# A change to a kernel

A Trainium2 kernel in Tile. Each change is traced through the code before it is run; then its result is given, and at the end why.

## The inputs

From the reference program:

~~~python
D_MODEL = 1024
BATCH = 1
SEQ = 1024
DEPTH = 1
CHUNK = 64
Q_BLOCK = 128
D_A = D_MODEL // 2
HEAD_A = 64
H_A = D_A // HEAD_A
DECAY_RANK = 64
AAA_RANK = 64
D_B = D_MODEL // 2
HEAD_B = 64
H_B = D_B // HEAD_B
RWKV_COLS = 4 * D_A + DECAY_RANK + AAA_RANK
FOX_COLS = 4 * D_B + H_B
GATE_COLS = 2 * D_MODEL
IN_COLS = RWKV_COLS + FOX_COLS + GATE_COLS
RMS_EPS = 1e-6
LNX_EPS = 64e-5
kernel_name = 'hybrid_rwkv7_fox_gated_block'
_first_inputs = setup_inputs
_narrow_inputs = setup_inputs
~~~

The reference program's inputs, by name, type and shape:

~~~text
x: float32 [1, 1024, 1024]
norm_g: float32 [1, 1024]
w_in: float32 [1, 1024, 6280]
shift_mu: float32 [1, 2176]
w_lora_up: float32 [1, 64, 512]
w0: float32 [1, 512]
a_lora_up: float32 [1, 64, 512]
a0: float32 [1, 512]
k_k: float32 [1, 512]
k_a: float32 [1, 512]
r_k: float32 [1, 8, 64]
lnx_w: float32 [1, 512]
lnx_b: float32 [1, 512]
f_bias: float32 [1, 8]
q_norm_g: float32 [1, 64]
k_norm_g: float32 [1, 64]
w_out_a: float32 [1, 512, 1024]
w_out_b: float32 [1, 512, 1024]
w_out: float32 [1, 1024, 1024]
final_norm_g: float32 [1024]
~~~

## The kernel

This version passes the check below. Parts that the changes do not touch are left out, as marked.

~~~python
# ... lines 1 to 5 stand in the diff
from concourse._compat import with_exitstack
from concourse.masks import make_identity
F32 = mybir.dt.float32
F32R = mybir.dt.float32r
I32 = mybir.dt.int32
AF = mybir.ActivationFunctionType
ALU = mybir.AluOpType
AX = mybir.AxisListType
PSUM = bass.MemoryType.PSUM
P = 128
S = 1024
D = 1024
KD = D // P
DA = 512
NP = DA // P
C = 64
NCH = S // C
HALF = 512
RMS_EPS = 1e-6
LNX_EPS = 64e-5
KAPPA = math.exp(-0.5)
COL_WD = 1536
COL_RGATE = 1664
COL_FQ = 2176
COL_FK = COL_FQ + 512
COL_FV = COL_FQ + 1024
COL_FGATE = COL_FQ + 1536
# ... lines 33 to 45 stand in the diff
    nc.vector.tensor_scalar(
        y.bitcast(I32), t.bitcast(I32), -1.0, float(0x5F3759DF), op0=ALU.mult, op1=ALU.add
    )
    for _ in range(3):
        nc.vector.tensor_mul(t, y, y)
        nc.vector.scalar_tensor_tensor(t, t, -0.5, x, op0=ALU.mult, op1=ALU.mult)
        nc.vector.scalar_tensor_tensor(y, t, 1.5, y, op0=ALU.add, op1=ALU.mult)
@with_exitstack
def kernel_body(
    ctx: ExitStack,
    tc: tile.TileContext,
    x, norm_g, w_in, shift_mu, w_lora_up, w0, a_lora_up, a0, k_k, k_a, r_k,
    lnx_w, lnx_b, f_bias, q_norm_g, k_norm_g, w_out_a, w_out_b, w_out, final_norm_g,
    out,
):
    nc = tc.nc
    x2 = x[0]
    w_in2 = w_in[0]
    cpool = ctx.enter_context(tc.tile_pool(name="cpool", bufs=1))
    wpool = ctx.enter_context(tc.tile_pool(name="wpool", bufs=2))
# ... lines 66 to 78 stand in the diff
    def add_rows(name, src):
        nonlocal n_rows
        n = src.shape[0]
        off[name] = n_rows
        nc.scalar.dma_start(rows[n_rows : n_rows + n, : src.shape[1]], src)
        n_rows += n
    def by128(v):
        return v.rearrange("(a b) -> a b", b=P)
    add_rows("g", by128(norm_g[0]))
    add_rows("mu", by128(shift_mu[0]))
    add_rows("w0", by128(w0[0]))
    add_rows("a0", by128(a0[0]))
    add_rows("kk", by128(k_k[0]))
    add_rows("ka", by128(k_a[0]))
    add_rows("lnb", by128(lnx_b[0]))
    add_rows("rk", r_k[0].rearrange("(a b) c -> a (b c)", b=2))
    for name, g in (("qg", q_norm_g), ("kg", k_norm_g)):
        off[name] = n_rows
        for h in range(2):
            nc.scalar.dma_start(rows[n_rows : n_rows + 1, 64 * h : 64 * h + 64], g)
        n_rows += 1
    col = cpool.tile([P, P], F32, tag="col", name="col")
# ... lines 101 to 118 stand in the diff
    derive("hw0", cs("w0", 0, 4), 0.5, 0.0, 4)
    derive("ha0", cs("a0", 0, 4), 0.5, 0.0, 4)
    derive("nkk", cs("kk", 0, 4), -1.0, 0.0, 4)
    derive("hkk", cs("kk", 0, 4), 0.5, 0.0, 4)
    derive("hka", cs("ka", 0, 4), 0.5, 0.0, 4)
    derive("oka", cs("ka", 0, 4), -0.5, 1.0, 4)
    gqk = cpool.tile([P, 1], F32, tag="gqk", name="gqk")
    nc.vector.scalar_tensor_tensor(gqk, cs("qg"), 0.125, cs("kg"), op0=ALU.mult, op1=ALU.mult)
    hctx = ctx.enter_context(ExitStack())
    hpool = hctx.enter_context(tc.tile_pool(name="hpool", bufs=1, side="right"))
    hTH = hpool.tile([P, KD, S], F32R, tag="hTH", name="hTH")
    hTL = hpool.tile([P, KD, S], F32R, tag="hTL", name="hTL")
    with tc.tile_pool(name="xpool", bufs=2) as xpool:
        for n in range(2):
            xts, dgs = [], []
            for j in range(4):
                t0 = n * HALF + j * P
# ... lines 136 to 141 left out
                nc.vector.tensor_scalar(
                    ss[:, 1:2], ss[:, 0:1], 1.0 / D, RMS_EPS, op0=ALU.mult, op1=ALU.add
                )
                rsqrt_newton(nc, ss[:, 2:3], ss[:, 1:2], ss[:, 3:4])
                dg = xpool.tile([P, P], F32, tag="dg", name=f"dg{n}_{j}", bufs=8)
                nc.vector.tensor_scalar(dg, ident, ss[:, 2:3], None, op0=ALU.mult)
                xts.append(xt)
                dgs.append(dg)
            for k in range(KD):
                ph = ps_pj(f"ph{n}_{k}")
                for j in range(4):
                    nc.tensor.matmul(
                        ph[:, j * P : (j + 1) * P], xts[j][:, k * P : (k + 1) * P], dgs[j],
                        start=True, stop=True,
                    )
                hs = slice(n * HALF, (n + 1) * HALF)
                nc.scalar.activation(hTH[:, k, hs], ph, AF.Copy, scale=cs("g", k))
# ... lines 159 to 169 stand in the diff
    def project(ps, wH, wL, rH, rL, n, nk=KD):
        ts_ = slice(n * HALF, (n + 1) * HALF)
        for k in range(nk):
            nc.tensor.matmul(ps, wH[:, k, :], rH[:, k, ts_], start=(k == 0), stop=False)
            nc.tensor.matmul(ps, wH[:, k, :], rL[:, k, ts_], start=False, stop=False)
            nc.tensor.matmul(ps, wL[:, k, :], rH[:, k, ts_], start=False, stop=(k == nk - 1))
    yab = dp.tile([8, P, S], F32, tag="yab", name="yab", bufs=1)
    gab = dp.tile([24, P, S], F32, tag="gab", name="gab", bufs=1)
# ... lines 178 to 192 stand in the diff
                o[:, 1:], ps[:, : HALF - 1], mu, t1[:, 1:], op0=ALU.mult, op1=ALU.add
# ... lines 194 to 200 stand in the diff
    zcol = cpool.tile([P, 1], F32, tag="zcol", name="zcol")
    nc.vector.memset(zcol, 0.0)
    ones2 = cpool.tile([P, 2], F32, tag="ones2", name="ones2")
    nc.vector.memset(ones2, 0.0)
    nc.vector.memset(ones2[0:64, 0:1], 1.0)
    nc.vector.memset(ones2[64:128, 1:2], 1.0)
    def gate_tile(j):
        def new(n):
            return opool.tile([P, HALF], F32, tag="gt", name=f"gt{j}_{n}", bufs=1)
        def store(n, t):
# ... lines 211 to 226 stand in the diff
            if j >= 20:
                nc.vector.scalar_tensor_tensor(t, t, 1.0, ps, op0=ALU.add, op1=ALU.mult)
# ... lines 229 to 237 stand in the diff
        mixpool.append(rp)
        lora = rp.tile([P, DA], F32, tag="lora", name="lora")
        nc.scalar.dma_start(lora[0:64, :], w_lora_up[0])
        nc.scalar.dma_start(lora[64:128, :], a_lora_up[0])
        lnw = rp.tile([P, DA], F32, tag="lnw", name="lnw")
        nc.scalar.dma_start(lnw, lnx_w.broadcast_to([P, DA]))
        rkb = rp.tile([P, NP, 2], F32, tag="rkb", name="rkb")
        for p in range(NP):
            nc.vector.tensor_scalar(rkb[:, p, :], ones2, cs("rk", p), None, op0=ALU.mult)
        mask = rp.tile([P, P], F32, tag="mask", name="mask")
        nc.gpsimd.memset(mask, 1.0)
        for h in range(2):
            for j in range(2):
                mm = mask[64 * h : 64 * h + 64, 64 * j : 64 * j + 64]
                nc.gpsimd.affine_select(
                    mm, mm, pattern=[[1, 64]], compare_op=ALU.is_gt if j == 0 else ALU.is_ge,
                    fill=0.0, base=0, channel_multiplier=-1,
# ... lines 255 to 262 left out
        def ew(name):
            return rp.tile([P, UC * (C + 1)], F32, tag="ew", name=name, bufs=EWB)
        def yw(name):
            return rp.tile([P, HALF], F32, tag="yw", name=name, bufs=YWB)
# ... lines 267 to 272 left out
        def bc(t, n, m):
            return t.unsqueeze(2).broadcast_to([P, n, m])
        def proj_rkv(p):
            out_ = {}
            for key, ct in (("k", 4 + p), ("r", p), ("v", 8 + p)):
                out_[key] = [
                    rp.tile([P, HALF], F32, tag=f"{key}x", name=f"{key}x{p}_{n}", bufs=XB) for n in range(2)
                ]
                mix(ct, lambda n, k=key: out_[k][n], f"{key}{p}")
            return out_
        def unit_prep(p, n, x_):
# ... lines 284 to 291 left out
            th = lora_tanh(A, dc("hw0", p), f"th{u}")
# ... lines 293 to 303 left out
            WC = rp.tile([P, UC], F32, tag="WC", name=f"WC{u}", bufs=2)
# ... lines 305 to 307 left out
            pss = ps_misc(f"pss{u}")
# ... lines 309 to 317 left out
            AR = rp.tile([P, UC, P], F32, tag="AR", name=f"AR{u}", bufs=2)
            BK = rp.tile([P, UC, P], F32, tag="BK", name=f"BK{u}")
            Q = rp.tile([P, 2, UC, P], F32, tag="Q", name=f"Q{u}", bufs=2)
            BKt = rp.tile([P, UC, 2, C], F32, tag="BKt", name=f"BKt{u}", bufs=2)
            SV = rp.tile([P, UC, 2, C], F32, tag="SV", name=f"SV{u}", bufs=2)
            TK = rp.tile([P, UC, 2, C], F32, tag="TK", name=f"TK{u}", bufs=2)
# ... lines 324 to 347 left out
            pv = ps_misc(f"pv{u}")
# ... lines 349 to 351 left out
            for e, src in ((0, A), (1, B)):
                nc.scalar.copy(SVv[B, :, e, :], pv[src].rearrange("p (b i) -> p b i", i=P))
            nc.vector.tensor_mul(ch(bV), ch(pv), bc(bon, 8, C))
            for g in range(2):
                pb = ps_misc(f"pb{u}_{g}")
                for j in range(4):
                    nc.tensor.transpose(pb[:, j * P : (j + 1) * P], BK[:, 4 * g + j, :], ident)
                nc.scalar.copy(BKt[:, 4 * g : 4 * g + 4].rearrange("p c h i -> p (c h i)"), pb)
            for h, q in ((0, A), (1, B)):
                for g in range(2):
                    psc = ps_misc(f"psc{u}_{g}_{h}")
                    for j in range(4):
                        c = 4 * g + j
                        nc.tensor.matmul(
                            psc[:, j * P : (j + 1) * P], BK[q, c, :], AR[q, c, :], start=True, stop=True
                        )
                    nc.vector.tensor_mul(
                        Q[:, h, 4 * g : 4 * g + 4, :], psc.rearrange("p (c t) -> p c t", t=P),
                        mask.unsqueeze(1).broadcast_to([P, 4, P]),
# ... lines 371 to 378 stand in the diff
                nc.sync.dma_start(
                    ld[i].transpose([1, 0, 2]), Qf[HB * i : HB * i + HB, :, HB * i : HB * i + HB]
# ... lines 381 to 413 stand in the diff
                        TKg[HB * i : HB * i + HB, h, :, HB * i : HB * i + HB],
# ... lines 415 to 421 stand in the diff
                    nc.tensor.matmul(
# ... lines 423 to 429 stand in the diff
                    nc.tensor.matmul(
                        pz[q1, g * HB : (g + 1) * HB], TW[q2, g, :], TK[q2, c, h, HB : 2 * HB], start=True, stop=True
# ... lines 432 to 465 stand in the diff
                    )
                nc.vector.tensor_copy(SV[A, c].rearrange("p h i -> p (h i)"), px[A, P : 2 * P])
                if gc < NCH - 1:
                    for h, q in ((0, A), (1, B)):
# ... lines 470 to 497 stand in the diff
            nc.vector.tensor_scalar(var, var, 1.0 / C, LNX_EPS, op0=ALU.mult, op1=ALU.add)
            rsqrt_newton(nc, rstd, var, tmp4)
            yv8 = yv.rearrange("p b h i -> p (b h) i")
            nc.vector.tensor_mul(yv8, yv8, bc(rstd, 8, C))
            yv4 = yv.rearrange("p b h i -> p b (h i)")
# ... lines 503 to 573 stand in the diff
            nc.vector.tensor_scalar(az, lff, -1.0, None, op0=ALU.mult)
            nc.vector.tensor_tensor(az, az, lff, op=ALU.min)
            nc.scalar.activation(az, az, AF.Exp)
            nc.scalar.activation(az, az, AF.Ln, bias=1.0)
            nc.vector.scalar_tensor_tensor(lff, lff, 0.0, az, op0=ALU.min, op1=ALU.subtract)
            tri = fp.tile([P, QB], F32, tag="acc", name="tri", bufs=1)
            nc.gpsimd.memset(tri, 1.0)
            nc.gpsimd.affine_select(
                tri[:, :P], tri[:, :P], pattern=[[1, P]], compare_op=ALU.is_ge, fill=0.0, base=0,
                channel_multiplier=-1,
            )
# ... lines 585 to 591 stand in the diff
            nc.vector.scalar_tensor_tensor(
                ncum.rearrange("p b h -> p (b h)"), pcs[:, 0:64], -1.0, run.rearrange("p b h -> p (b h)"),
                op0=ALU.mult, op1=ALU.subtract,
            )
        def project_qk(p):
# ... lines 597 to 604 stand in the diff
                sq = fp.tile([P, HALF], F32, tag="sq", name=name)
                nc.scalar.activation(sq, ps, AF.Square)
                for b in range(4):
                    o = o0 + 2 * (4 * n + b)
                    nc.tensor.matmul(pss[:, o : o + 2], sq[:, b * P : (b + 1) * P], ones2, start=True, stop=True)
            wH, wL = load_w(w_in2[:, COL_FK + p * P : COL_FK + (p + 1) * P], KD, f"fk{p}")
            for n in range(2):
                ps = ps_pj(f"pfk{p}_{n}")
                project(ps, wH, wL, hTH, hTL, n)
                for h, q in ((0, A), (1, B)):
                    nc.scalar.copy(KA[q, h, HS[n]], ps[q])
                    nc.vector.tensor_sub(KL[q, HS[n]], ps[q], KA[q, h, HS[n]])
                squares(ps, 16, n, f"fsk{p}_{n}")
            KAf = KA.bitcast(F32)
# ... lines 619 to 648 stand in the diff
                sums = fp.tile([P, QB], F32, tag="sums", name=f"sums{p}_{qb}", bufs=1)
                pos = []
                for h, q, qo in ((0, A, B), (1, B, A)):
                    hd = 2 * p + h
                    u = f"{p}_{qb}_{h}"
                    Sx = fp.tile([P, 8, QB], F32, tag="S", name=f"S{u}", bufs=2)[:, :nb, :]
                    for kg in range(nb // 2):
                        psS = ps_misc(f"psS{u}_{kg}")
                        for j in range(2):
                            kb = 2 * kg + j
                            ks = slice(kb * P, (kb + 1) * P)
                            o = psS[:, j * QB : (j + 1) * QB]
                            nc.tensor.matmul(o, KA[:, h, ks], QA[:, h, qs], start=True, stop=False)
                            nc.tensor.matmul(o, KL[q, ks], QA[q, h, qs], start=False, stop=True)
                            if j == 0:
                                nc.scalar.activation(
                                    Sx[:, kb, :], o, AF.Identity, bias=ncum[:, kb, hd : hd + 1],
                                    scale=sk[:, kb, h : h + 1],
                                )
                            else:
                                nc.vector.tensor_scalar(
                                    Sx[:, kb, :], o, sk[:, kb, h : h + 1], ncum[:, kb, hd : hd + 1],
                                    op0=ALU.mult, op1=ALU.add,
                                )
                            if kg == qb:
                                w = P if j == 0 else QB
                                nc.gpsimd.affine_select(
                                    Sx[:, kb, :w], Sx[:, kb, :w], pattern=[[1, w]], compare_op=ALU.is_ge,
                                    fill=-1e30, base=-P * j, channel_multiplier=-1,
                                )
                    acc = fp.tile([P, QB], F32, tag="acc", name=f"acc{u}", bufs=1)
# ... lines 680 to 686 stand in the diff
                        nc.vector.tensor_sub(sv, sv, mx.unsqueeze(1).broadcast_to([P, 2, QB]))
                        nc.scalar.activation(sv, sv, AF.Exp)
                        PH = fp.tile([P, 2, QB], F32R, tag="PH", name=f"PH{u}_{kg}", bufs=2)
                        PL = fp.tile([P, 2, QB], F32R, tag="PL", name=f"PL{u}_{kg}", bufs=2)
                        nc.scalar.copy(PH, sv)
# ... lines 692 to 716 stand in the diff
    mL = mp.tile([P, KD, S], F32R, tag="mL", name="mL")
    def load_wo(pool, i):
        oH = pool.tile([P, KD, HALF], F32R, tag="woH", name=f"woH{i}")
        oL = pool.tile([P, KD, HALF], F32R, tag="woL", name=f"woL{i}")
        for k in range(KD):
            t = pool.tile([P, HALF], F32, tag="wot", name=f"wot{i}_{k}", bufs=2)
            nc.sync.dma_start(t, w_out[0][k * P : (k + 1) * P, i * HALF : (i + 1) * HALF])
            nc.scalar.copy(oH[:, k, :], t)
            nc.gpsimd.tensor_sub(oL[:, k, :], t, oH[:, k, :])
        return oH, oL
    with tc.tile_pool(name="yp", bufs=1, reuse_waits="tile") as yp:
        yH = yp.tile([P, 8, S], F32R, tag="yH", name="yH")
        yL = yp.tile([P, 8, S], F32R, tag="yL", name="yL")
        for j in range(8):
            for n in range(2):
                t = yp.tile([P, HALF], F32, tag="yt", name=f"yt{j}_{n}", bufs=2)
                g = yp.tile([P, HALF], F32, tag="yg", name=f"yg{j}_{n}", bufs=2)
# ... lines 734 to 738 left out
        for c in range(KD):
# ... lines 740 to 742 left out
            for n in range(2):
                m = []
                for j, (wH, wL) in enumerate((wa_, wb_)):
                    g = yp.tile([P, HALF], F32, tag="tg", name=f"tg{c}_{n}_{j}", bufs=3)
                    nc.sync.dma_start(g, gab[8 * j + c, :, HS[n]])
                    ps = ps_pj(f"pm{c}_{n}_{j}")
# ... lines 749 to 757 left out
    zp = ctx.enter_context(tc.tile_pool(name="zp", bufs=1, reuse_waits="tile"))
# ... lines 759 to 763 left out
    for i, (oH, oL) in enumerate((wo0, wo1)):
        cols = slice(i * HALF, (i + 1) * HALF)
        for b in range(8):
            bs = slice(b * P, (b + 1) * P)
            xt = zp.tile([P, HALF], F32, tag="xz", name=f"xz{i}_{b}", bufs=2)
            nc.sync.dma_start(xt, x2[bs, cols])
            ps = ps_pj(f"pz{i}_{b}")
# ... lines 771 to 793 left out
def kernel(**inputs):
# ... lines 795 to 801 left out
    for name in _INS:
        a = _np.ascontiguousarray(inputs[name])
        arrays[f"in_{name}_dram"] = a
        args.append(nc.dram_tensor(f"in_{name}_dram", a.shape, _mybir.dt.from_np(a.dtype), kind="ExternalInput").ap())
    for i, (shape, dtype) in enumerate(_OUTS):
        dt = _mybir.dt.from_np(_np.dtype(dtype))
        args.append(nc.dram_tensor(f"out_{i}_dram", shape, dt, kind="ExternalOutput").ap())
# ... lines 809 to 812 left out
~~~

## The check

Each version is built for the chip and then run in the instruction-level simulator with its race detector on. The run must end, and the outputs must be finite and agree with the reference within bounds. A version can fail by a data race, a semaphore race, a deadlock, NaN or inf, wrong values, a read of memory that it has not written, or a refusal by the build. The simulator fills memory that was never written with NaN and refuses most reads of bytes that still belong to an earlier tile. Tile gives a tile its slot at its first write; tiles of one tag take their slots in the order in which the code first writes them, while other ready work may be reordered; a deadlock over slots is found when the kernel is built. The race detector takes semaphore waits and drains, with what follows from them, as order. Queue order serves between TensorE's matmuls and transposes, except in the row-tile case below; on another engine it does not order a compute instruction's write after an earlier compute instruction's read, whatever the distance. It also counts as data races, when nothing orders them, two engines on one PSUM bank and 32-partition quadrant, reads included; two matmuls from different row tiles of one tiling mode into one bank and quadrant; and two Pool instructions in which different Q7 cores both read or both write the same 16 partitions, the cores being counted from each operand's start partition. A wait on an engine's compute instruction covers its earlier compute instructions. Most reads of SBUF or PSUM bytes last written under another tensor's name are refused, padding included.

## Change 1, to the kernel above

~~~diff
--- before.py
+++ after.py
@@ -1,5 +1,5 @@
 import math
-from contextlib import ExitStack
+from contextlib import ExitStack, contextmanager
 import concourse.bass as bass
 import concourse.tile as tile
 from concourse import bass_isa, mybir
@@ -33,13 +33,17 @@
 COL_FF = COL_FQ + 2048
 COL_GA = 4232
 COL_GB = 5256
-EWB = 7
+PJB = 2
+FB = 1
+EWB = 5
 YWB = 2
 XB = 2
 KLB = 1
-QNB = 2
+QNB = 1
 QKFIRST = False
-RFILL = [4, 5, 5, 4]
+LATER = 1000000
+T1B = 1
+RFILL = 14
 FFILL = [1, 2, 2, 1]
 def rsqrt_newton(nc, y, x, t):
     nc.vector.tensor_scalar(t.bitcast(I32), x.bitcast(I32), 1, None, op0=ALU.arith_shift_right)
@@ -66,13 +70,20 @@
     opool = ctx.enter_context(tc.tile_pool(name="opool", bufs=1))
     dp = ctx.enter_context(tc.tile_pool(name="dp", bufs=2, space=bass.MemoryType.DRAM))
     pp = ctx.enter_context(tc.tile_pool(name="pp", bufs=1, space=PSUM))
-    def ps_pj(name):
-        return pp.tile([P, HALF], F32, tag="pj", name=name, bufs=3)
-    def ps_misc(name):
-        return pp.tile([P, HALF], F32, tag="misc", name=name, bufs=2)
+    def ps_pj(name, tag="pj"):
+        return pp.tile([P, HALF], F32, tag=tag, name=name, bufs=PJB if tag == "pj" else 1)
+    def ps_misc(name, tag="misc"):
+        return pp.tile([P, HALF], F32, tag=tag, name=name, bufs=2 if tag == "misc" else 1)
+    @contextmanager
+    def order(offset):
+        tc.cur_priority += offset
+        yield
+        tc.cur_priority -= offset
     ident = cpool.tile([P, P], F32, tag="ident", name="ident")
     make_identity(nc, ident)
-    rows = cpool.tile([P, P], F32, tag="rows", name="rows")
+    rctx = ctx.enter_context(ExitStack())
+    rpool = rctx.enter_context(tc.tile_pool(name="rpool", bufs=1, side="right"))
+    rows = rpool.tile([P, P], F32, tag="rows", name="rows")
     nc.vector.memset(rows, 0.0)
     off = {}
     n_rows = 0
@@ -101,18 +112,18 @@
     pc = ps_misc("pc")
     nc.tensor.transpose(pc[:, :P], rows, ident)
     nc.vector.tensor_copy(col, pc[:, :P])
+    rctx.close()
     def cs(name, j=0, n=1):
         return col[:, off[name] + j : off[name] + j + n]
-    dcol = cpool.tile([P, 64], F32, tag="dcol", name="dcol")
     doff = {}
-    n_d = 0
+    n_d = n_rows
     def derive(name, src, m, a, n):
         nonlocal n_d
         doff[name] = n_d
-        nc.vector.tensor_scalar(dcol[:, n_d : n_d + n], src, m, a, op0=ALU.mult, op1=ALU.add)
+        nc.vector.tensor_scalar(col[:, n_d : n_d + n], src, m, a, op0=ALU.mult, op1=ALU.add)
         n_d += n
     def dc(name, j=0):
-        return dcol[:, doff[name] + j : doff[name] + j + 1]
+        return col[:, doff[name] + j : doff[name] + j + 1]
     derive("om", cs("mu", 0, 17), -1.0, 1.0, 17)
     derive("gmu", cs("mu", 13, 4), 0.5, 0.0, 4)
     derive("gom", cs("mu", 13, 4), -0.5, 0.5, 4)
@@ -159,11 +170,13 @@
                 nc.vector.scalar_tensor_tensor(
                     hTL[:, k, hs], ph, cs("g", k), hTH[:, k, hs], op0=ALU.mult, op1=ALU.subtract
                 )
-    def load_w(src, nk, name):
-        w = wpool.tile([P, KD, P], F32, tag="w", name=f"w_{name}", bufs=1)[:, :nk, :]
+    fpool = hctx.enter_context(tc.tile_pool(name="fpool", bufs=1, side="right"))
+    def load_w(src, nk, name, kind="w"):
+        pool = wpool if kind == "w" else fpool
+        wH = pool.tile([P, KD, P], F32R, tag=f"{kind}H", name=f"{kind}H_{name}", bufs=2 if kind == "w" else FB)[:, :nk, :]
+        wL = pool.tile([P, KD, P], F32R, tag=f"{kind}L", name=f"{kind}L_{name}", bufs=2 if kind == "w" else FB)[:, :nk, :]
+        w = pool.tile([P, KD, P], F32, tag=kind, name=f"{kind}_{name}", bufs=1)[:, :nk, :]
         nc.sync.dma_start(w, src.rearrange("(k p) c -> p k c", p=P))
-        wH = wpool.tile([P, KD, P], F32R, tag="wH", name=f"wH_{name}")[:, :nk, :]
-        wL = wpool.tile([P, KD, P], F32R, tag="wL", name=f"wL_{name}")[:, :nk, :]
         nc.scalar.copy(wH, w)
         nc.gpsimd.tensor_sub(wL, w, wH)
         return wH, wL
@@ -178,15 +191,16 @@
     HS = [slice(0, HALF), slice(HALF, S)]
     A, B = slice(0, 64), slice(64, 128)
     mixpool = []
-    def mix(ct, dst, name, halved=False, then=None):
-        wH, wL = load_w(w_in2[:, ct * P : (ct + 1) * P], KD, name)
-        mu = dc("gmu", ct - 13) if halved else cs("mu", ct)
-        om = dc("gom", ct - 13) if halved else dc("om", ct)
+    def mix(ct, dst, name, gate=False, then=None):
+        wH, wL = load_w(w_in2[:, ct * P : (ct + 1) * P], KD, name, "f" if gate else "w")
+        mu = dc("gmu", ct - 13) if gate else cs("mu", ct)
+        om = dc("gom", ct - 13) if gate else dc("om", ct)
+        g = "f" if gate else ""
         last = zcol
         for n in range(2):
-            ps = ps_pj(f"ps_{name}{n}")
+            ps = ps_pj(f"ps_{name}{n}", g + "pj")
             project(ps, wH, wL, hTH, hTL, n)
-            t1 = mixpool[0].tile([P, HALF], F32, tag="t1", name=f"t1_{name}{n}", bufs=2)
+            t1 = mixpool[0].tile([P, HALF], F32, tag=g + "t1", name=f"t1_{name}{n}", bufs=T1B)
             nc.scalar.activation(t1, ps, AF.Copy, scale=om)
             o = dst(n)
             nc.vector.scalar_tensor_tensor(
@@ -194,7 +208,7 @@
             )
             nc.vector.scalar_tensor_tensor(o[:, 0:1], last, mu, t1[:, 0:1], op0=ALU.mult, op1=ALU.add)
             if n == 0:
-                last = mixpool[0].tile([P, 1], F32, tag="last", name=f"last_{name}", bufs=2)
+                last = mixpool[0].tile([P, 1], F32, tag=g + "last", name=f"last_{name}", bufs=2)
                 nc.vector.tensor_copy(last, ps[:, HALF - 1 : HALF])
             if then is not None:
                 then(n, o)
@@ -211,16 +225,16 @@
             nc.scalar.dma_start(gab[j, :, HS[n]], t)
         if 16 <= j < 20:
             def silu(n, t):
-                th = mixpool[0].tile([P, HALF], F32, tag="t1", name=f"gth{j}_{n}", bufs=2)
+                th = mixpool[0].tile([P, HALF], F32, tag="ft1", name=f"gth{j}_{n}", bufs=T1B)
                 nc.scalar.activation(th, t, AF.Tanh)
                 nc.vector.scalar_tensor_tensor(t, th, 1.0, t, op0=ALU.add, op1=ALU.mult)
                 store(n, t)
-            mix(13 + j - 16, new, f"gg{j}", halved=True, then=silu)
+            mix(13 + j - 16, new, f"gg{j}", gate=True, then=silu)
             return
         c0 = COL_GA + j * P if j < 16 else COL_FGATE + (j - 20) * P
-        wH, wL = load_w(w_in2[:, c0 : c0 + P], KD, f"gg{j}")
+        wH, wL = load_w(w_in2[:, c0 : c0 + P], KD, f"gg{j}", "f")
         for n in range(2):
-            ps = ps_pj(f"ps_gg{j}_{n}")
+            ps = ps_pj(f"ps_gg{j}_{n}", "fpj")
             project(ps, wH, wL, hTH, hTL, n)
             t = new(n)
             nc.scalar.activation(t, ps, AF.Tanh, scale=0.5)
@@ -229,9 +243,10 @@
             store(n, t)
     gates = list(range(16, 20)) + list(range(16)) + list(range(20, 24))
     def fill(n):
-        for _ in range(n):
-            if gates:
-                gate_tile(gates.pop(0))
+        with order(LATER):
+            for _ in range(n):
+                if gates:
+                    gate_tile(gates.pop(0))
     UC = NCH // 2
     HB = 32
     with tc.tile_pool(name="rp", bufs=1) as rp:
@@ -371,8 +386,7 @@
                     )
             NG = 2 * UC
             lt = rp.tile([2 * NG, HB * HB], F32, tag="lt", name=f"lt{u}")
-            tt = rp.tile([2 * NG, HB * HB], F32, tag="tt", name=f"tt{u}")
-            lt3, tt3 = (t.rearrange("p (s t) -> p s t", t=HB) for t in (lt, tt))
+            lt3 = lt.rearrange("p (s t) -> p s t", t=HB)
             ld = dp.tile([2, NG, HB, HB], F32, tag="ld", name=f"ld{u}")
             Qf = Q.rearrange("p h c t -> p (h c) t")
             for i in range(2):
@@ -381,33 +395,28 @@
                 )
             nc.sync.dma_start(lt3, ld.rearrange("i g s t -> (i g) s t"))
             for g in range(2):
-                pk = ps_misc(f"pk{u}_{g}")
+                pk = ps_misc(f"pk{u}_{g}", "late")
                 pkv = pk[A].rearrange("p (c h i) -> p c h i", h=2, i=C)
                 for j in range(4):
                     c = 4 * g + j
                     for h in range(2):
                         nc.tensor.matmul(pkv[:, j, h, :], Q[B, h, c, 0:C], SV[B, c, h, :], start=True, stop=True)
                 nc.scalar.copy(TK[B, 4 * g : 4 * g + 4].rearrange("p c h i -> p (c h i)"), pk[A])
-            nc.vector.tensor_copy(tt, lt)
-            nc.vector.memset(tt[:, 0 : HB * HB : HB + 1], 1.0)
+            nc.vector.memset(lt[:, 0 : HB * HB : HB + 1], 1.0)
             for s in range(1, HB - 1):
                 m = HB - 1 - s
                 tmp = rp.tile([2 * NG, 256], F32, tag="etmp", name=f"etmp{u}_{s}", bufs=2)
                 tm = tmp[:, : s * m].rearrange("p (u t) -> p u t", t=m)
                 nc.vector.tensor_mul(
                     tm, lt3[:, s, s + 1 :].unsqueeze(1).broadcast_to([2 * NG, s, m]),
-                    tt3[:, :s, s].unsqueeze(2).broadcast_to([2 * NG, s, m]),
-                )
-                nc.vector.tensor_add(tt3[:, :s, s + 1 :], tt3[:, :s, s + 1 :], tm)
-            nc.vector.tensor_copy(lt3[:NG].transpose([0, 2, 1]), tt3[:NG])
+                    lt3[:, :s, s].unsqueeze(2).broadcast_to([2 * NG, s, m]),
+                )
+                nc.vector.tensor_add(lt3[:, :s, s + 1 :], lt3[:, :s, s + 1 :], tm)
             td = dp.tile([2, NG, HB, HB], F32, tag="td", name=f"td{u}")
-            nd = dp.tile([NG, HB, HB], F32, tag="nd", name=f"nd{u}")
-            nc.sync.dma_start(td.rearrange("i g s t -> (i g) s t"), tt3)
-            nc.sync.dma_start(nd, lt3[:NG])
+            nc.sync.dma_start(td.rearrange("i g s t -> (i g) s t"), lt3)
             TW = rp.tile([P, HALF], F32, tag="TW", name=f"TW{u}").rearrange("p (g t) -> p g t", t=HB)
             TKg = TK.rearrange("p c h t -> p h c t")
             q1, q2 = slice(0, HB), slice(HB, 2 * HB)
-            nc.sync.dma_start(TW[q1], nd.transpose([1, 0, 2]))
             for i in range(2):
                 for h in range(2):
                     nc.sync.dma_start(
@@ -415,7 +424,9 @@
                         td[i, UC * h : UC * h + UC].transpose([1, 0, 2]),
                     )
             nc.gpsimd.memset(TK[q2, :, :, 0:HB], 0.0)
-            pw = ps_misc(f"pw{u}")
+            for h in range(2):
+                nc.vector.transpose(TW[q1, UC * h : UC * h + UC, :], TKg[q1, h, :, 0:HB])
+            pw = ps_misc(f"pw{u}", "late")
             for h in range(2):
                 for c in range(UC):
                     g = UC * h + c
@@ -423,7 +434,7 @@
                         pw[q2, g * HB : (g + 1) * HB], Q[q1, h, c, HB : 2 * HB], TW[q1, g, :], start=True, stop=True
                     )
             nc.scalar.copy(TW[q2].rearrange("p c s -> p (c s)"), pw[q2, :])
-            pz = ps_misc(f"pz{u}")
+            pz = ps_misc(f"pz{u}", "late")
             for h in range(2):
                 for c in range(UC):
                     g = UC * h + c
@@ -432,34 +443,32 @@
                     )
             nc.scalar.copy(TKg[q1, :, :, HB : 2 * HB], pz[q1, :].rearrange("p (h c t) -> p h c t", h=2, t=HB))
             return dict(AR=AR, Q=Q, BKt=BKt, SV=SV, TK=TK, WC=WC, bV=bV)
-        state = {}
+        states = [rp.tile([P, 2, C], F32, tag=f"state{j}", name=f"state{j}") for j in range(2)]
+        for t in states:
+            nc.gpsimd.memset(t, 0.0)
         def unit_chain(p, n, d):
             AR, Q, BKt, SV, TK, WC = (d[k] for k in ("AR", "Q", "BKt", "SV", "TK", "WC"))
             u = f"{p}_{n}"
-            py = [
-                pp.tile([P, HALF], F32, tag=f"y{h}", name=f"py{u}_{h}")[:, : UC // 2 * C].rearrange(
-                    "p (b i) -> p b i", i=C
-                )
-                for h in range(2)
-            ]
-            st_c = state.get(p)
+            py = pp.tile([P, HALF], F32, tag="y", name=f"py{u}").rearrange("p (b h i) -> p b h i", h=2, i=C)
             for c in range(UC):
                 gc = UC * n + c
                 px = pp.tile([P, HALF], F32, tag="xus", name=f"px{u}_{c}")
                 tq = A if c % 2 == 0 else B
+                st_c, st_n = states[gc % 2], states[1 - gc % 2]
                 xs = rp.tile([64, 2, C], F32, tag="xs", name=f"xs{u}_{c}", bufs=2)
                 if gc == 0:
                     nc.vector.tensor_copy(xs, TK[B, 0])
                 else:
-                    for h, q in ((0, A), (1, B)):
-                        nc.tensor.matmul(px[q, 0:C], AR[q, c, 0:C], st_c[q], start=True, stop=True)
-                    for h, q in ((0, A), (1, B)):
-                        nc.vector.tensor_add(xs[:, h, :], px[q, 0:C], TK[B, c, h, :])
-                    for h, q in ((0, A), (1, B)):
-                        nc.tensor.matmul(py[h][tq, c // 2, :], AR[q, c, C:], st_c[q], start=True, stop=False)
+                    nc.tensor.matmul(px[A, 0:P], AR[:, c, 0:C], st_c.rearrange("p h i -> p (h i)"), start=True, stop=True)
+                    nc.vector.tensor_add(xs, px[A, 0:P].rearrange("p (h i) -> p h i", h=2), TK[B, c])
+                    nc.tensor.matmul(
+                        py[tq, c // 2].rearrange("p h i -> p (h i)"), AR[:, c, C:],
+                        st_c.rearrange("p h i -> p (h i)"), start=True, stop=False,
+                    )
                     if gc < NCH - 1:
                         ws = rp.tile([P, C], F32, tag="ws", name=f"ws{u}_{c}", bufs=2)
-                        nc.scalar.activation(ws, st_c, AF.Copy, scale=WC[:, c : c + 1])
+                        for h, q in ((0, A), (1, B)):
+                            nc.scalar.activation(ws[q], st_c[q, h, :], AF.Copy, scale=WC[q, c : c + 1])
                 for h in range(2):
                     nc.tensor.matmul(
                         px[A, P + h * C : P + (h + 1) * C], TK[A, c, h, :], xs[:, h, :], start=True, stop=True
@@ -470,28 +479,25 @@
                         nc.tensor.matmul(
                             px[q, 2 * P : 2 * P + C], BKt[:, c, h, :], SV[:, c, h, :], start=True, stop=True
                         )
-                    st_n = rp.tile([P, C], F32, tag="state", name=f"st{u}_{c}", bufs=2)
-                    if gc == 0:
-                        nc.vector.tensor_scalar(st_n, px[:, 2 * P : 2 * P + C], WC[:, 0:1], None, op0=ALU.mult)
-                    else:
-                        nc.vector.scalar_tensor_tensor(
-                            st_n, px[:, 2 * P : 2 * P + C], WC[:, c : c + 1], ws, op0=ALU.mult, op1=ALU.add
-                        )
-                    st_c = st_n
+                    for h, q in ((0, A), (1, B)):
+                        o = px[q, 2 * P : 2 * P + C]
+                        if gc == 0:
+                            nc.vector.tensor_scalar(st_n[q, h, :], o, WC[q, 0:1], None, op0=ALU.mult)
+                        else:
+                            nc.vector.scalar_tensor_tensor(
+                                st_n[q, h, :], o, WC[q, c : c + 1], ws[q], op0=ALU.mult, op1=ALU.add
+                            )
                 for h in range(2):
                     nc.tensor.matmul(
-                        py[h][tq, c // 2, :], Q[:, h, c, C:], SV[:, c, h, :], start=(gc == 0), stop=True
-                    )
-            state[p] = st_c
+                        py[tq, c // 2, h, :], Q[:, h, c, C:], SV[:, c, h, :], start=(gc == 0), stop=(gc == 0 or h == 1)
+                    )
             yv = yw(f"yv{u}").rearrange("p (b h i) -> p b h i", h=2, i=C)
             st = rp.tile([P, 4, 8], F32, tag="st", name=f"stat{u}")
             mean, var, rstd, tmp4 = (st[:, j, :] for j in range(4))
             meanv = mean.rearrange("p (b h) -> p b h", h=2)
-            for h in range(2):
-                nc.vector.tensor_reduce(meanv[:, :, h], py[h], axis=AX.X, op=ALU.add)
+            nc.vector.tensor_reduce(meanv, py, axis=AX.X, op=ALU.add)
             nc.vector.tensor_scalar(mean, mean, 1.0 / C, None, op0=ALU.mult)
-            for h in range(2):
-                nc.vector.tensor_sub(yv[:, :, h, :], py[h], bc(meanv[:, :, h], 4, C))
+            nc.vector.tensor_sub(yv, py, meanv.unsqueeze(3).broadcast_to([P, 4, 2, C]))
             yq = yw(f"yq{u}")
             nc.scalar.activation(yq, yv.rearrange("p b h i -> p (b h i)"), AF.Square)
             nc.vector.tensor_reduce(var, ch(yq), axis=AX.X, op=ALU.add)
@@ -503,71 +509,81 @@
             nc.vector.tensor_mul(yv4, yv4, lnw[:, p * P : (p + 1) * P].unsqueeze(1).broadcast_to([P, 4, P]))
             yvf = yv.rearrange("p b h i -> p (b h i)")
             nc.vector.tensor_add(yvf, yvf, d["bV"])
-            pt = pp.tile([P, HALF], F32, tag="xus", name=f"pt{u}")
+            pt = ps_misc(f"pt{u}", "late")
             for j in range(4):
                 nc.tensor.transpose(pt[:, j * P : (j + 1) * P], yv4[:, j, :], ident)
             yo = yw(f"yo{u}")
             nc.scalar.activation(yo, pt, AF.Identity, bias=cs("lnb", p))
             nc.sync.dma_start(yab[p, :, HS[n]], yo)
-        x_ = proj_rkv(0)
-        for p in range(NP):
-            for n in range(2):
-                d = unit_prep(p, n, x_)
-                unit_chain(p, n, d)
-            if p + 1 < NP:
-                x_ = proj_rkv(p + 1)
-            fill(RFILL[p])
+        units = [(p, n) for p in range(NP) for n in range(2)]
+        fill(RFILL)
+        xs_ = {0: proj_rkv(0)}
+        ds = {units[0]: unit_prep(0, 0, xs_[0])}
+        for i, (p, n) in enumerate(units):
+            if i + 1 < len(units):
+                p1, n1 = units[i + 1]
+                ds[p1, n1] = unit_prep(p1, n1, xs_[p1])
+                if n1 == 1 and p1 + 1 < NP:
+                    xs_[p1 + 1] = proj_rkv(p1 + 1)
+            with order(-LATER):
+                unit_chain(p, n, ds.pop((p, n)))
     HD = 64
     QB = 256
     with tc.tile_pool(name="fp", bufs=1, reuse_waits="tile") as fp:
-        VH = fp.tile([P, 8, 4, 192], F32R, tag="VH", name="VH")
-        VL = fp.tile([P, 8, 4, 192], F32R, tag="VL", name="VL")
-        nc.gpsimd.memset(VH[:, :, :, 64:128].bitcast(F32), 1.0)
-        nc.gpsimd.memset(VL[:, :, :, 64:128].bitcast(F32), 0.0)
+        vparts = {}
         fb = fp.tile([P, 8], F32, tag="fb", name="fb")
         nc.scalar.dma_start(fb, f_bias.broadcast_to([P, 8]))
         lf = fp.tile([P, 8, 8], F32, tag="lf", name="lf")
         ncum = fp.tile([P, 8, 8], F32, tag="ncum", name="ncum")
-        def project_v():
+        def project_v(cb):
             VC = 264
             KH = KD // 2
-            for cb in range(2):
-                ncol = 256 if cb == 0 else VC
-                c0 = COL_FV + 256 * cb
-                parts = []
-                for kh in range(2):
-                    rs_ = slice(kh * KH * P, (kh + 1) * KH * P)
-                    w = wpool.tile([P, KH, VC], F32, tag="w", name=f"wv{cb}_{kh}", bufs=1)[:, :, :ncol]
+            ncol = VC if cb == 0 else 256
+            c0 = COL_FV + 256 * cb
+            vs_ = []
+            for g in range(2):
+                p = 2 * cb + g
+                VH = fp.tile([P, 8, 192], F32R, tag="VH", name=f"VH{p}", bufs=3)
+                VL = fp.tile([P, 8, 192], F32R, tag="VL", name=f"VL{p}", bufs=3)
+                nc.gpsimd.memset(VH[:, :, 64:128].bitcast(F32), 1.0)
+                nc.gpsimd.memset(VL[:, :, 64:128].bitcast(F32), 0.0)
+                vparts[p] = VH, VL
+                vs_.append((VH, VL))
+            parts = []
+            for kh in range(2):
+                rs_ = slice(kh * KH * P, (kh + 1) * KH * P)
+                wH = wpool.tile([P, KH, VC], F32R, tag="wH", name=f"wvH{cb}_{kh}", bufs=2)[:, :, :ncol]
+                wL = wpool.tile([P, KH, VC], F32R, tag="wL", name=f"wvL{cb}_{kh}", bufs=2)[:, :, :ncol]
+                w = wpool.tile([P, KH, VC], F32, tag="w", name=f"wv{cb}_{kh}", bufs=1)[:, :, :ncol]
+                nc.sync.dma_start(
+                    w[:, :, 0:256], w_in2[rs_, c0 : c0 + 256].rearrange("(k p) c -> p k c", p=P)
+                )
+                if cb == 0:
                     nc.sync.dma_start(
-                        w[:, :, 0:256], w_in2[rs_, c0 : c0 + 256].rearrange("(k p) c -> p k c", p=P)
-                    )
-                    if cb == 1:
-                        nc.sync.dma_start(
-                            w[:, :, 256:VC], w_in2[rs_, COL_FF : COL_FF + 8].rearrange("(k p) c -> p k c", p=P)
-                        )
-                    wH = wpool.tile([P, KH, VC], F32R, tag="wH", name=f"wvH{cb}_{kh}")[:, :, :ncol]
-                    wL = wpool.tile([P, KH, VC], F32R, tag="wL", name=f"wvL{cb}_{kh}")[:, :, :ncol]
-                    nc.scalar.copy(wH, w)
-                    nc.vector.tensor_sub(wL, w, wH)
-                    parts.append((wH, wL))
-                for b in range(8):
-                    bs = slice(b * P, (b + 1) * P)
-                    pv = ps_pj(f"pfv{cb}_{b}")
-                    o = pv[:, :ncol]
-                    for k in range(KD):
-                        wH, wL = parts[k // KH]
-                        kk = k % KH
-                        nc.tensor.matmul(o, hTH[:, k, bs], wH[:, kk, :], start=(k == 0), stop=False)
-                        nc.tensor.matmul(o, hTH[:, k, bs], wL[:, kk, :], start=False, stop=False)
-                        nc.tensor.matmul(o, hTL[:, k, bs], wH[:, kk, :], start=False, stop=(k == KD - 1))
-                    pvv = pv[:, 0:256].rearrange("p (g h i) -> p g h i", g=2, h=2)
-                    for h in range(2):
-                        vs = slice(128 * h, 128 * h + 64)
-                        vh = VH[:, b, 2 * cb : 2 * cb + 2, vs]
-                        nc.scalar.copy(vh, pvv[:, :, h, :])
-                        nc.vector.tensor_sub(VL[:, b, 2 * cb : 2 * cb + 2, vs], pvv[:, :, h, :], vh)
-                    if cb == 1:
-                        nc.vector.tensor_add(lf[:, b, :], pv[:, 256:VC], fb)
+                        w[:, :, 256:VC], w_in2[rs_, COL_FF : COL_FF + 8].rearrange("(k p) c -> p k c", p=P)
+                    )
+                nc.scalar.copy(wH, w)
+                nc.gpsimd.tensor_sub(wL, w, wH)
+                parts.append((wH, wL))
+            for b in range(8):
+                bs = slice(b * P, (b + 1) * P)
+                pv = ps_pj(f"pfv{cb}_{b}")
+                o = pv[:, :ncol]
+                for k in range(KD):
+                    wH, wL = parts[k // KH]
+                    kk = k % KH
+                    nc.tensor.matmul(o, hTH[:, k, bs], wH[:, kk, :], start=(k == 0), stop=False)
+                    nc.tensor.matmul(o, hTH[:, k, bs], wL[:, kk, :], start=False, stop=False)
+                    nc.tensor.matmul(o, hTL[:, k, bs], wH[:, kk, :], start=False, stop=(k == KD - 1))
+                pvv = pv[:, 0:256].rearrange("p (g h i) -> p g h i", g=2, h=2)
+                for g, (VH, VL) in enumerate(vs_):
+                    vh = VH[:, b, :].rearrange("p (c i) -> p c i", i=64)[:, 0:3:2, :]
+                    nc.scalar.copy(vh, pvv[:, g])
+                    nc.vector.tensor_sub(
+                        VL[:, b, :].rearrange("p (c i) -> p c i", i=64)[:, 0:3:2, :], pvv[:, g], vh
+                    )
+                if cb == 0:
+                    nc.vector.tensor_add(lf[:, b, :], pv[:, 256:VC], fb)
         def forget():
             lff = lf.rearrange("p b h -> p (b h)")
             az = fp.tile([P, 64], F32, tag="az", name="az")
@@ -585,7 +601,7 @@
             pcs = ps_misc("pcs")
             nc.tensor.matmul(pcs[:, 0:64], tri[:, :P], lff, start=True, stop=True)
             nc.tensor.matmul(pcs[:, 64:128], tri[:, P:], lff, start=True, stop=True)
-            run = fp.tile([P, 8, 8], F32, tag="run", name="run")
+            run = fp.tile([P, 8, 8], F32, tag="az", name="run")
             nc.vector.memset(run[:, 0, :], 0.0)
             for b in range(1, 8):
                 nc.vector.tensor_add(run[:, b, :], pcs[:, 56 + 8 * b : 64 + 8 * b], run[:, b - 1, :])
@@ -597,8 +613,7 @@
             KA = fp.tile([P, 2, S], F32R, tag="KA", name=f"KA{p}", bufs=2)
             QA = fp.tile([P, 2, S], F32R, tag="QA", name=f"QA{p}", bufs=2)
             KL = fp.tile([P, S], F32R, tag="KL", name=f"KL{p}", bufs=KLB)
-            qn = [fp.tile([P, HALF], F32, tag="qn", name=f"qn{p}_{n}", bufs=QNB) for n in range(2)]
-            ssq = fp.tile([P, 2, 32], F32, tag="ssq", name=f"ssq{p}")
+            ssq = fp.tile([P, 2, 32], F32, tag="az", name=f"ssq{p}")
             rr = fp.tile([P, 32], F32, tag="rr", name=f"rr{p}", bufs=2)
             pss = pp.tile([P, HALF], F32, tag="xus", name=f"fss{p}")
             def squares(ps, o0, n, name):
@@ -619,30 +634,34 @@
             nc.sync.dma_start(KAf[B, 0, :], KAf[A, 0, :])
             nc.sync.dma_start(KAf[A, 1, :], KAf[B, 1, :])
             wH, wL = load_w(w_in2[:, COL_FQ + p * P : COL_FQ + (p + 1) * P], KD, f"fq{p}")
+            ms, tmp = ssq[:, 0, :], ssq[:, 1, :]
+            def rstd(e):
+                nc.vector.tensor_scalar(ms[:, e], pss[:, e], 1.0 / HD, RMS_EPS, op0=ALU.mult, op1=ALU.add)
+                rsqrt_newton(nc, rr[:, e], ms[:, e], tmp[:, e])
+            rstd(slice(16, 32))
             for n in range(2):
                 ps = ps_pj(f"pfq{p}_{n}")
                 project(ps, wH, wL, hTH, hTL, n)
-                nc.vector.tensor_scalar(qn[n], ps, gqk, None, op0=ALU.mult)
+                qn = fp.tile([P, HALF], F32, tag="qn", name=f"qn{p}_{n}", bufs=QNB)
+                nc.vector.tensor_scalar(qn, ps, gqk, None, op0=ALU.mult)
                 squares(ps, 0, n, f"fsq{p}_{n}")
-            ms, tmp = ssq[:, 0, :], ssq[:, 1, :]
-            nc.vector.tensor_scalar(ms, pss[:, 0:32], 1.0 / HD, RMS_EPS, op0=ALU.mult, op1=ALU.add)
-            rsqrt_newton(nc, rr, ms, tmp)
-            for n in range(2):
+                rstd(slice(8 * n, 8 * n + 8))
                 rb = fp.tile([P, HALF], F32, tag="sq", name=f"rb{p}_{n}")
                 nc.vector.tensor_copy(
                     rb.rearrange("p (g i) -> p g i", i=HD),
                     rr[:, 8 * n : 8 * n + 8].unsqueeze(2).broadcast_to([P, 8, HD]),
                 )
-                pq = pp.tile([P, HALF], F32, tag="xus", name=f"fpq{p}_{n}")
+                pq = ps_misc(f"fpq{p}_{n}")
                 for j in range(4):
                     js = slice(j * P, (j + 1) * P)
                     nc.tensor.transpose(pq[:, js], rb[:, js], ident)
-                nc.vector.tensor_mul(qn[n], qn[n], pq)
+                nc.vector.tensor_mul(qn, qn, pq)
                 for h, q, qo in ((0, A, B), (1, B, A)):
-                    nc.scalar.copy(QA[q, h, HS[n]], qn[n][q])
-                    nc.vector.tensor_sub(QA[qo, h, HS[n]], qn[n][q], QA[q, h, HS[n]])
+                    nc.scalar.copy(QA[q, h, HS[n]], qn[q])
+                    nc.vector.tensor_sub(QA[qo, h, HS[n]], qn[q], QA[q, h, HS[n]])
             return KA, QA, KL, rr[:, 16:32].rearrange("p (b h) -> p b h", h=2)
         def attend(p, KA, QA, KL, sk):
+            VH, VL = vparts[p]
             for qb in range(4):
                 nb = 2 * qb + 2
                 qs = slice(qb * QB, (qb + 1) * QB)
@@ -680,7 +699,7 @@
                     nc.vector.tensor_reduce(acc, Sx.transpose([0, 2, 1]), axis=AX.X, op=ALU.max)
                     mx = fp.tile([P, QB], F32, tag="mx", name=f"mx{u}", bufs=1)
                     nc.gpsimd.partition_all_reduce(mx, acc, P, bass_isa.ReduceOp.max)
-                    po = pp.tile([P, HALF], F32, tag=f"y{h}", name=f"po{u}")[:, :QB]
+                    po = pp.tile([P, HALF], F32, tag="y" if h else "late", name=f"po{u}")[:, :QB]
                     vs = slice(64 * h, 64 * h + P)
                     for kg in range(nb // 2):
                         sv = Sx[:, 2 * kg : 2 * kg + 2, :]
@@ -692,25 +711,27 @@
                         nc.vector.tensor_sub(PL, sv, PH)
                         for j in range(2):
                             kb = 2 * kg + j
-                            nc.tensor.matmul(po, VH[:, kb, p, vs], PH[:, j, :], start=(kb == 0), stop=False)
-                            nc.tensor.matmul(po, VH[:, kb, p, vs], PL[:, j, :], start=False, stop=False)
-                            nc.tensor.matmul(po, VL[:, kb, p, vs], PH[:, j, :], start=False, stop=(kb == nb - 1))
+                            nc.tensor.matmul(po, VH[:, kb, vs], PH[:, j, :], start=(kb == 0), stop=False)
+                            nc.tensor.matmul(po, VH[:, kb, vs], PL[:, j, :], start=False, stop=False)
+                            nc.tensor.matmul(po, VL[:, kb, vs], PH[:, j, :], start=False, stop=(kb == nb - 1))
                     nc.scalar.copy(sums[q], po[qo])
                     pos.append(po)
                 nc.vector.reciprocal(sums, sums)
                 for h, q in ((0, A), (1, B)):
                     nc.vector.tensor_mul(sums[q], pos[h][q], sums[q])
                 nc.sync.dma_start(yab[4 + p, :, qs], sums)
-        project_v()
+        project_v(0)
         forget()
         qk = project_qk(0)
+        fill(24)
         for p in range(4):
-            nxt = project_qk(p + 1) if p < 3 and QKFIRST else None
-            attend(p, *qk)
-            if p < 3 and not QKFIRST:
+            if p < 3:
                 nxt = project_qk(p + 1)
+            with order(-LATER):
+                attend(p, *qk)
             qk = nxt
-            fill(FFILL[p])
+            if p == 0:
+                project_v(1)
     hctx.close()
     mp = ctx.enter_context(tc.tile_pool(name="mp", bufs=1, side="right", reuse_waits="tile"))
     mH = mp.tile([P, KD, S], F32R, tag="mH", name="mH")
~~~

### Trace

1. Hunks in order.
- Constants: `EWB` 7 to 5, `QNB` 2 to 1, `RFILL` 14, `KLB = 1` unchanged, new `PJB = 2`, `FB`, `T1B`, `LATER`.
- PSUM helpers take a tag; `order` shifts `tc.cur_priority`.
- `rows` moves to `rpool`; `dcol` merges into `col`.
- `load_w` gains a `kind`, with `fpool` for gate weights; `mix` and `gate_tile` use tags `fpj`, `ft1`, `flast`.
- Inverse: `tt` and `nd` go, `lt` is updated in place, and `TW[q1]` comes from `nc.vector.transpose`. `pk`, `pw`, `pz`, `pt` use tag `late`.
- Chain: two persistent `states`, one `py` bank.
- Unit loop: prep one unit ahead of the chain.
- Forget-attention half: `VH`/`VL` per pair with bufs 3, `run` and `ssq` on tag `az`, `fpq` on `misc`, `po` on `y`/`late`, and `project_qk(p + 1)` before `attend(p)`.

2. PSUM banks. `pj` 2, `fpj` 1, `misc` 2, `late` 1, `xus` 1 and `y` 1 make 8 banks. The Trainium skill gives 8 banks per partition, so this fits exactly.

3. `rows` and `col`. `rctx.close()` follows the transpose that reads `rows`, and `hpool` opens on the right side afterwards. The rows count is 8+17+4+4+4+4+4+4+1+1 = 51. The derived columns are 17+4+4+4+4+4+4+4 = 45. 51+45 = 96 of 128 columns, so they fit. The copy `col <- pc[:, :P]` precedes the derives, so no derived column is overwritten.

4. Gates. `fill(14)` pops 16..19 and 0..9; only 16..19 use `mixpool[0]`, which is `rp`. The later `fill(24)` takes 10..15 and 20..23, which use `opool` and `fpool` and not `mixpool[0]`, so nothing touches the closed `rp`. With `ft1` at one slot, `t1` is read by both `scalar_tensor_tensor` calls before `th` is written, so the slot frees in order.

5. In-place inverse. Step s reads row s, columns after s, and column s of rows below s; it writes rows below s, columns after s. Row s is first modified at step s+1, so it is still original when read. At s=1 row 0 is updated, at s=15 rows 0..14, at s=30 rows 0..29; the values match the old `tt`. The old `TW[a,g,b]` was `tt[g,b,a]`. `TKg[s,h,c,t]` holds `tt[g,s,t]`, and a 32×32 block transpose gives that same value. The Trainium skill names the 32×32 block transpose from SBUF to SBUF on VectorE; how the builder treats this 3-D view is not shown.

6. States. Both are zeroed, and only `st_n[q, h, :]` is written with h matching q, so the off-diagonal blocks stay zero and K=128 sums only the right head. At gc=0 states[1] is written; gc=1 reads it and writes states[0]; gc=15 reads states[1] and writes nothing. A new p restarts at gc=0 without reading a state. The `py` group starts over 128 columns, then h=0 and h=1 add to it. The next chunk's start is on the other 64 partitions, hence other quadrants, and leaves those bits alone.

7. Does prep one ahead block the chain? `AR`, `Q`, `BKt`, `SV`, `TK`, `WC` have two slots. prep(u+2) is traced after chain(u), so slots free. On `late`, `pt` of unit u follows `pz` of unit u+1, whose prep needs only chain(u-1)'s slots. The `bV` allocation and the number of live `ew` tiles against `EWB = 5` are in lines left out, so this stays open.

8. Space in the attention half, in bytes per partition. `fp`: V parts 36864, `KA`+`QA` 32768, `KL` 4096, `qn`+`sq` 4096, `S` 16384, `acc`+`mx`+`sums` 3072, `PH`+`PL` 8192, small tiles about 1056; total 106528. Others: `hTH`+`hTL` 65536, `fpool` 12288, `wpool` 5×4224 = 21120, `gt` 2048, `cpool` about 1100. The sum is 208620 against about 212800. It fits.

9. Tag `az`: `az`, `run`, `ssq0`, … are each dead before the next is written. `rstd(slice(16, 32))` reads columns the two key squares wrote; `rstd(slice(8*n, 8*n+8))` reads the eight that query half n wrote. This is sound. `rr`, `KA`, `QA` with two slots hold pairs p and p+1.

10. Does `KL` tolerate the new order? The tile is `KL ... bufs=KLB` with `KLB = 1`. Now `nxt = project_qk(p + 1)` is traced before `attend(p, *qk)`. For p=0, `nc.vector.tensor_sub(KL[q, HS[n]], ps[q], KA...)` writes KL1, whose only slot belongs to KL0. KL0 is freed after its last reader in attend(0), `nc.tensor.matmul(o, KL[q, ks], QA[q, h, qs], ...)`. This alone would only delay project_qk(1), if attend(0) can run by itself.

11. Can attend(0) run without project_qk(1)? Its scores use `psS = ps_misc(...)`, tag `misc`. The change also puts `pq = ps_misc(f"fpq{p}_{n}")` on `misc`. In the code fpq1_0 and fpq1_1 are written before the first psS of attend(0). Tiles of one tag are first written in code order, so psS of pair 0 must follow both. The `order(-LATER)` priority does not alter the order within a tag.

12. Can fpq1_0 be written without KL1? It transposes `rb`, from `rr[:, 0:8]`, from `pss[:, 0:8]`, from `squares(ps, 0, ...)` of pfq1_0. `pj` has `PJB = 2` slots and the order is pfk1_0, pfk1_1, pfq1_0. pfk1_0 is freed only after its `KL` subtraction reads `ps[q]`; pfk1_1 likewise. Both are blocked on KL0, so pfq1_0 gets no bank.

13. The cycle closes: KL1 waits for attend(0); its first psS waits for fpq1_0 and fpq1_1; those wait for pfq1_0; that waits for a `pj` slot held by pfk1_0 or pfk1_1; those wait for the KL1 write. The earlier version ran `attend(p, *qk)` first with `QKFIRST` False, and had `pq` on `xus`, so it met no such ring.

14. `VH` with three slots: VH3 needs VH0, freed after attend(0), and project_v(1) is traced after that. It adds no second cycle.

15. Weighing. The cycle of step 13 holds on every schedule that keeps tag order and is met while slots are allotted at build, ahead of any run. The open `ew` count and the transpose view rank below it. The forecast is a deadlock over slots.

Verdict before the run: it deadlocks (chance of passing: 5 in 100).

### Result

The version deadlocked.

~~~text
DeadlockException: Deadlock detected!
Tile VH3_7510 (needed by I-7512, InstMemset from kernel.py::548) is waiting for a slot of tag 'VH' of pool 'fp' (bufs=3); all of that tag's slots are held by VH0_5658, VH1_5662, VH2_7506.
Tile VL3_7511 (needed by I-7513, InstMemset from kernel.py::549) is waiting for a slot of tag 'VL' of pool 'fp' (bufs=3); all of that tag's slots are held by VL0_5659, VL1_5663, VL2_7507.
Tile KL1_6788 (needed by I-6824, InstTensorTensor from kernel.py::631) is waiting for a slot of tag 'KL' of pool 'fp' (bufs=1); all of that tag's slots are held by KL0_5944.
Tile pfq1_0_6888 (needed by I-6889, InstMatmult from kernel.py::186) is waiting for a slot of tag 'pj' of pool 'pp' (bufs=2); all of that tag's slots are held by pfk1_0_6798, pfk1_1_6833.
Tile w_fk2_7766 (needed by I-7767, InstDMACopy from kernel.py::179) is waiting for a slot of tag 'w' of pool 'wpool' (bufs=1); all of that tag's slots are held by wv1_1_7522.
Tile wvH1_1_7520 (needed by I-7524, InstTensorCopy from kernel.py::565) is waiting for a slot of tag 'wH' of pool 'wpool' (bufs=2); all of that tag's slots are held by wH_fq1_6870, wvH1_0_7514.
If the tiles on a line above must be live at the same time, raise bufs= for their tag or give some of them another tag.
  line 830, in kernel: with _tile.TileContext(nc) as tc:
~~~

## Trying a fix

Steps 10 to 13 found this ring: KL1 waits at line 631 on KL0 (bufs=1), and pfq1_0 on pfk1_0 and pfk1_1 (bufs=2). The VH3, VL3, wvH1_1 and w_fk2 lines queue behind it. `KLB = 2` breaks it, and lf moves onto tag sq for space.

~~~diff
--- before.py
+++ after.py
@@ -39,5 +39,5 @@
 YWB = 2
 XB = 2
-KLB = 1
+KLB = 2
 QNB = 1
 QKFIRST = False
@@ -534,5 +534,5 @@
         fb = fp.tile([P, 8], F32, tag="fb", name="fb")
         nc.scalar.dma_start(fb, f_bias.broadcast_to([P, 8]))
-        lf = fp.tile([P, 8, 8], F32, tag="lf", name="lf")
+        lf = fp.tile([P, 8, 8], F32, tag="sq", name="lf")
         ncum = fp.tile([P, 8, 8], F32, tag="ncum", name="ncum")
         def project_v(cb):
~~~

KL1 gets its own slot, so both key banks drain and fpq1_0 and fpq1_1 precede psS without needing attend(0). KL2 waits only for attend(0), already traced. The slot adds 4096 bytes; lf, dead after forget and before the first squares, gives back 256. With cpool padded to 1120 the total is 212480 of about 212800. Tight space, the left-out `ew` lines and faults that build stop hid remain the risk. Chance of passing: 70 in 100.

The patched version passed the check.

The build got past the slots and the whole check passed, though the patched version was not run on a chip. The patch cures the fault: a second `KL` slot breaks the ring and keeps `project_qk(p + 1)` ahead of attend. It gives up 4096 bytes. Moving `lf` onto `sq` returns 256, and makes the first squares wait for the last read of `lf` in `forget`. Whether that move was needed is not shown, since neither hunk was run alone.

## Why change 1 failed

The rule that decides the case is the stated one for tiles: those of one tag are first written in code order, and a new tile needs a free slot at its first write. `order(-LATER)` does not alter that order within `misc`. The message names no `misc` tile, so that link rests on the rule and the printed lines.

Before the change one `KL` was enough: with `QKFIRST` False, attend ran first, and `pq` stood on `xus`.

On a chip. The build stops while the instructions are being ordered, so no program exists and nothing reaches a chip.

The trace in hindsight. Steps 10 to 13 decided it; the message confirms the `KL` and `pj` waits.

Step 3 is false: "The derived columns are 17+4+4+4+4+4+4+4 = 45". Eight `derive` calls of four columns follow the 17 (gmu, gom, hw0, ha0, nkk, hkk, hka, oka), so 49, and 51+49 = 100 of 128; the fit still holds.

Step 14 stands: VH3 is listed, but its holder VH0 merely awaits attend(0). Step 7 left the `ew` count open on unprinted lines; no `ew` tile is among those waiting, and the patched version passes with `EWB = 5`. It passes with the transpose view of step 5 as well.

To carry over. When a producer for the next iteration is moved ahead of the current consumer, check each tag it writes for too few slots while the current consumer still holds some, and whether the consumer must itself wait, by the code order of a shared tag, for tiles of that same producer.
